# A change to a kernel

A Trainium2 kernel in Tile. Each change is traced through the code before it is run; then its result is given, and at the end why.

## The inputs

From the reference program:

~~~python
D_MODEL = 1024
BATCH = 1
SEQ = 2048
DEPTH = 1
CHUNK = 64
HEAD_DIM = 64
SGU_BLOCK = 128
A_GROUPS = 4
A_WIDTH = A_GROUPS * HEAD_DIM
B_HEADS = 6
B_WIDTH = B_HEADS * HEAD_DIM
DECAY_LORA = 64
AAA_LORA = 64
MV_LORA = 32
C_HEADS = 6
C_WIDTH = C_HEADS * HEAD_DIM
LEFT_CHUNKS = 8
BAND = (LEFT_CHUNKS + 1) * CHUNK
REL_CLIP = 256
MIX_WIDTH = A_WIDTH + B_WIDTH + C_WIDTH
A_COLS = 3 * A_WIDTH
B_SHIFT_COLS = 3 * B_WIDTH + DECAY_LORA + AAA_LORA
B_COLS = B_SHIFT_COLS + B_WIDTH
C_COLS = 4 * C_WIDTH
PROJ_COLS = A_COLS + B_COLS + C_COLS
DEEPNORM_ALPHA = (2 * DEPTH) ** 0.25
DEEPNORM_BETA = (8 * DEPTH) ** -0.25
LN_EPS = 1e-5
GN_EPS = 64e-5
kernel_name = 'hybrid_sgu_rwkv7_chunkattn_deepnorm'
_first_inputs = setup_inputs
_narrow_inputs = setup_inputs
~~~

The reference program's inputs, by name, type and shape:

~~~text
x: float32 [1, 2048, 1024]
c: float32 [1, 1024]
w_ada: float32 [1, 1024, 3072]
b_ada: float32 [1, 3072]
w_in: float32 [1, 1024, 3968]
sgu_ln_g: float32 [1, 256]
sgu_ln_b: float32 [1, 256]
w_spatial: float32 [1, 4, 128, 128]
b_spatial: float32 [1, 4, 128]
mu_shift: float32 [1, 1280]
w_decay0: float32 [1, 384]
w_decay2: float32 [1, 64, 384]
a0: float32 [1, 384]
a2: float32 [1, 64, 384]
k_k: float32 [1, 384]
k_a: float32 [1, 384]
r_k: float32 [1, 6, 64]
lnx_g: float32 [1, 384]
lnx_b: float32 [1, 384]
v0: float32 [0, 384]
v1: float32 [0, 384, 32]
v2: float32 [0, 32, 384]
rel_bias: float32 [1, 6, 513]
w_out: float32 [1, 1024, 1024]
ln_g: float32 [1, 1024]
ln_b: float32 [1, 1024]
~~~

## The kernel

This version passes the check below. Parts that the changes do not touch are left out, as marked.

~~~python
import math
from contextlib import ExitStack
import concourse.bass as bass
import concourse.tile as tile
from concourse import mybir
from concourse._compat import with_exitstack
F32 = mybir.dt.float32
F32R = mybir.dt.float32r
AF = mybir.ActivationFunctionType
ALU = mybir.AluOpType
AX = mybir.AxisListType
T = 2048
D = 1024
KT = 8
U = 512
NU = T // U
HALF = 2
C = 64
NOSYNC = mybir.DependencyInfo(mybir.DependencyClass.NoSync, mybir.DependencyReason.DATA)
NC8 = U // C
# ... lines 21 to 35 stand in the diff
NCST = 514
# ... lines 37 to 43 stand in the diff
        self.port = [0.0, 0.0]
        self.dma = 0.0
        self.pending = {e: [] for e in ("DVE", "ACT", "POOL", "SP")}
        self.order = {e: [] for e in self.pending}
# ... lines 48 to 53 stand in the diff
        self.tiles[name] = [[], s[-bufs] if len(s) >= bufs else None, s[-1] if s else None, None]
        s.append(name)
    def slot_done(self, tag, bufs):
        s = self.slots.get(tag, [])
        return len(s) < bufs or all(self.done(o) for o, _, _ in self.tiles[s[-bufs]][0])
    def done(self, o):
# ... lines 60 to 64 left out
    def box(ap):
        sh = tuple(ap.tensor.shape)
# ... lines 67 to 73 left out
    def access(self, op, ap, write):
        name = ap.tensor.name
        t = self.tiles.setdefault(name, [[], None, None, None])
        if t[1] is not None:
            for o, _, _ in self.tiles[t[1]][0]:
                (op.same if o.eng == op.eng != "SP" else op.deps).append(o)
            t[1] = None
        if t[3] is None:
            t[3] = op
            if t[2] and self.tiles[t[2]][3] is not op and self.tiles[t[2]][3]:
                op.first.append(self.tiles[t[2]][3])
        elif t[3] is not op:
            op.first.append(t[3])
        b = self.box(ap)
        bank = bass.MemoryType.PSUM in str(ap.space).upper()
        for o, w, c in t[0]:
            if bank and o.eng != op.eng:
                op.deps.append(o)
            elif (w or write) and o is not op:
                if o.eng == op.eng != "SP":
                    op.same.append(o)
                elif b[0] < c[1] and c[0] < b[1] and b[2] < c[3] and c[2] < b[3]:
                    op.deps.append(o)
        t[0].append((op, write, b))
        if len(t[0]) > 60:
            t[0][:] = [x for x in t[0] if x[1] or not self.done(x[0])]
    def add(self, eng, kind, ins, extra=()):
        op = Op()
        op.eng, op.ins, op.prio, op.seq, op.start, op.end, op.port, op.nbytes = eng, ins, self.prio, self.seq, None, None, False, 0
        self.seq += 1
        op.deps, op.first, op.same, op.lat = list(extra), [], [], self.SEM
# ... lines 105 to 111 left out
        size = lambda a: math.prod([int(n) for _, n in a.ap][1:]) if len(a.ap) > 1 else 1
        n = max([size(a) for a in outs + ins_] or [1])
        psum = lambda a: str(a.space).upper().find(bass.MemoryType.PSUM) >= 0
        ps = any(psum(a) for a in ins_ + outs)
# ... lines 116 to 118 left out
        if eng == "DVE":
            if kind in ("tensor_copy", "tensor_scalar"):
                fast = not ps and n > 1
# ... lines 122 to 126 left out
            else:
# ... lines 128 to 130 left out
                op.port = len(wide) > 1 or (len(wide) == 1 and len(cols) > 0 and not ps)
# ... lines 132 to 142 left out
        elif eng == "SP":
            u = 0.43
            op.nbytes = 4 * math.prod([int(c) for _, c in outs[0].ap])
# ... lines 146 to 148 left out
        else:
            self.pending[eng].append(op)
        return op
    def pe(self, op, kind, ins_, outs):
        while any(d.end is None for d in op.deps + op.first + op.same):
            assert self.step(1e9), "the tensor engine waits for ever"
        t = max([self.free["PE"]] + [d.end + d.lat for d in op.deps])
        n = math.prod([int(c) for _, c in outs[0].ap][1:])
# ... lines 157 to 164 left out
        elif mode == (128, 128):
            c = 2 * max(n * 0.00083, 0.112)
        else:
            c = max(2 * (0.00083 * n + 0.00083 * m) / ((128 // mode[0]) * (128 // mode[1]) if 32 not in mode else 4), 0.048)
            if mode == (64, 64):
                c *= 2
# ... lines 171 to 176 stand in the diff
        best = None
        for e, p in self.pending.items():
            c = None
            for o in p:
                if any(d.end is None for d in o.deps) or any(d.end is None for d in o.first) or any(d.end is None for d in o.same):
                    continue
                r = max([0.0] + [d.end + d.lat for d in o.deps] + [d.start for d in o.first])
                r = max(r, self.free[e])
                late = r - (0.25 if o.prio >= 5 else 0.0)
                k = (max(late, self.free[e]), -o.prio, o.seq)
# ... lines 187 to 200 left out
        if o.eng == "SP":
# ... lines 202 to 205 left out
        o.deps = o.first = o.same = ()
        self.order[o.eng].append(o)
# ... lines 208 to 220 left out
class Engine:
    def __init__(self, model, eng, name):
        self.m, self.e, self.n = model, eng, name
    def __getattr__(self, kind):
        f = getattr(self.e, kind)
        def call(*a, **k):
            r = f(*a, **k)
            self.m.add(self.n, "pow" if ALU.pow in a else kind, r.ins)
            return r
        return call
# ... lines 231 to 237 stand in the diff
    nc = tc.nc
    md = Model(tc)
    PE, V, A, G, SP = (Engine(md, e, n) for e, n in ((nc.tensor, "PE"), (nc.vector, "DVE"), (nc.scalar, "ACT"), (nc.gpsimd, "POOL"), (nc.sync, "SP")))
    pool = ctx.enter_context(tc.tile_pool(name="sb", bufs=1))
    psum = ctx.enter_context(tc.tile_pool(name="ps", bufs=1, space=bass.MemoryType.PSUM))
    dram = ctx.enter_context(tc.tile_pool(name="dr", bufs=1, space=bass.MemoryType.DRAM))
    cnt = [0]
    def sb(shape, tag, bufs=1, dt=F32):
        cnt[0] += 1
        t = pool.tile(shape, dt, tag=tag, bufs=bufs, name=f"{tag}_{cnt[0]}")
        md.alloc(t, tag, bufs)
        return t
    def dr(shape, tag, bufs=1):
        cnt[0] += 1
        t = dram.tile(shape, F32, tag=tag, bufs=bufs, name=f"{tag}_{cnt[0]}")
        md.alloc(t, tag, bufs)
        return t
    BANKS = dict(pj=2, at=1, rwp=1, rc=1, sc=1)
    def ps(tag, shape=(128, 512)):
        cnt[0] += 1
        t = psum.tile(list(shape), F32, tag=tag, bufs=BANKS[tag], name=f"{tag}_{cnt[0]}")
        md.alloc(t, "ps_" + tag, BANKS[tag])
        return t
    def pj():
        return ps("pj")
    def at():
        return ps("at")
    def rwp():
        return ps("rwp")
# ... lines 267 to 272 left out
    def mm(o, l, r, start=True, stop=True):
        i = PE.matmul(o, l, r, start=start, stop=stop)
        in_order(i.ins)
        return i.ins
    def tr(o, i, idn):
        in_order(PE.transpose(o, i, idn).ins)
    def R(*aps, banks=()):
# ... lines 280 to 287 stand in the diff
    cent = kc[:, K_CENT:K_CENT + 128]
# ... lines 289 to 316 stand in the diff
            room = sb([128, U], tag, bufs=bufs)
        SP.dma_start(room, xt[k * 128:(k + 1) * 128, u * U:(u + 1) * U])
        return room
    def h_tile(k, u, h, x_t):
# ... lines 321 to 327 stand in the diff
        last_v[0] = V.tensor_tensor(lo, x_t, hi.bitcast(F32), ALU.subtract).ins.name
        h[0].append(hi)
        h[1].append(lo)
    omu = sb([128, 40], "omu")
    V.tensor_scalar(omu[:, 0:34], pvt[:, P_MULO:P_MULO + 34], -1.0, 1.0, ALU.mult, ALU.add)
    hp = sb([128, 3, 6], "hp")
    for p in range(3):
        b = P_PAIR + p * N_PAIR
        V.tensor_scalar(hp[:, p, 0:1], pvt[:, b + 3:b + 4], 0.5, None, ALU.mult)
        V.tensor_scalar(hp[:, p, 1:2], pvt[:, b + 4:b + 5], 0.5, None, ALU.mult)
        V.tensor_scalar(hp[:, p, 2:3], pvt[:, b + 5:b + 6], 0.5, None, ALU.mult)
        V.tensor_scalar(hp[:, p, 3:4], pvt[:, b + 5:b + 6], -1.0, None, ALU.mult)
        V.tensor_scalar(hp[:, p, 4:5], pvt[:, b + 6:b + 7], 0.5, None, ALU.mult)
        V.tensor_scalar(hp[:, p, 5:6], pvt[:, b + 6:b + 7], -0.5, 1.0, ALU.mult, ALU.add)
    tts = [sb([128, NC8, 2, C], f"tt{n}") for n in range(2)]
    for t in tts:
# ... lines 344 to 349 left out
    kcar = [dr([128, U], f"kcar{p}") for p in range(3)]
    vcar = [dr([128, U], f"vcar{p}") for p in range(3)]
    ydr = [[dr([128, U], f"y{m}_{u}") for u in range(NU)] for m in range(KT)]
    done = set()
    held, let_go = {}, set()
# ... lines 355 to 357 left out
    def take(tag, key):
        held.setdefault(tag, []).append(key)
# ... lines 360 to 362 left out
        while not all(k in done for k in keys):
            yield None
    def next_h(u):
        h = ([], [])
        wide = [sb([128, 2, U], "wr", bufs=2) for _ in range(2)]
        xs = [h_load(k, u, wide[k // 2][:, k % 2] if k < 4 else None) for k in range(6)]
        def step(k):
            h_tile(k, u, h, xs[k])
            if 3 < k < 6:
                xs.append(h_load(k + 2, u))
            if k == KT - 1:
# ... lines 374 to 377 left out
    def keep(g, hi, lo):
        kept[g] = dr([128, 2, KT, 128], f"win{g}")
        for n, parts in enumerate((hi, lo)):
            m = KT // len(parts)
            for i, z in enumerate(parts):
                SP.dma_start(kept[g][:, n, i * m:(i + 1) * m], z.bitcast(F32))
    def raw_w(g):
        wr = sb([128, KT, 128], "wr", bufs=2)
        SP.dma_start(wr, win[g])
        return wr
    def split_w(g, wr):
        wl = sb([128, KT, 128], "wl", bufs=2, dt=F32R)
        wh = sb([128, KT, 128], "wh", bufs=2, dt=F32R)
        if g in kept:
            SP.dma_start(wh.bitcast(F32), kept[g][:, 0])
            SP.dma_start(wl.bitcast(F32), kept[g][:, 1])
            return wh, wl
        A.copy(wh, wr)
# ... lines 396 to 409 stand in the diff
                yield None
            take(tag, key)
        hh, hl = hcur[0]
        pts = {}
        pend = [(k, i) for k in range(KT) for i in range(len(items))]
        while pend:
            for k, i in pend:
                (evac, key, _, _), (wh, wl) = items[i]
                if R(wh, wl, hh[k], hl[k], banks=() if i in pts else ("pj",))():
# ... lines 419 to 423 left out
            if i not in pts:
                pts[i] = pj()
            left = sum(z == i for _, z in pend)
            mm(pts[i], wh[:, k, :], hh[k], left == KT - 1, False)
            mm(pts[i], wh[:, k, :], hl[k], False, False)
            mm(pts[i], wl[:, k, :], hh[k], False, not left)
            if not left:
                got[key] = evac(pts[i])
                done.add(key)
            if then and not sum(z == k for z, _ in pend):
# ... lines 434 to 440 stand in the diff
        yield from until(*keys)
        yield R(*[got[k] for k in keys])
    def mixer(slot, mucol, tag, bufs):
        def ev(pt):
            m = pvt[:, mucol:mucol + 1]
            o = sb([128, U], tag, bufs=bufs)
            A.activation(o, pt, AF.Copy, scale=omu[:, mucol - P_MULO:mucol - P_MULO + 1])
            V.scalar_tensor_tensor(o[:, 1:U], pt[:, 0:U - 1], m, o[:, 1:U], ALU.mult, ALU.add)
            V.scalar_tensor_tensor(o[:, 0:1], lastc[:, slot:slot + 1], m, o[:, 0:1], ALU.mult, ALU.add)
# ... lines 450 to 452 left out
    def gater(tag, bufs):
        def ev(pt):
            o = sb([128, U], tag, bufs=bufs)
            A.activation(o, pt, AF.Tanh, scale=0.5)
            V.scalar_tensor_tensor(o, o, 1.0, pt, ALU.add, ALU.mult)
            return o
        return ev
    def copier(tag, bufs, scale=1.0):
        def ev(pt):
            o = sb([128, U], tag, bufs=bufs)
            A.activation(o, pt, AF.Copy, scale=scale)
            return o
        return ev
    def widen(cols, tag, bufs=1):
# ... lines 467 to 473 left out
    def store_y(m, u, o):
        SP.dma_start(ydr[m][u], o)
        done.add(("y", m, u))
# ... lines 477 to 479 left out
    def rwkv_prep(p, u, before):
        yield from need(("lo", u), ("k", p, u), ("r", p, u), ("v", p, u))
        lo, k, r, v = (got[n] for n in (("lo", u), ("k", p, u), ("r", p, u), ("v", p, u)))
        b = P_PAIR + p * N_PAIR
        col = lambda i: pvt[:, b + i:b + i + 1]
        hcol = lambda i: hp[:, p, i:i + 1]
        lm = lora_t[:, p * 128:(p + 1) * 128]
        yield R(lo, banks=("rwp", "at"))
        pz, pa = rwp(), at()
        mm(pz, lm[0:64], lo[0:64, :])
        mm(pa, lm[64:128], lo[64:128, :])
        thz = sb([128, U], "ra")
        A.activation(thz, pz, AF.Tanh, bias=hcol(0), scale=0.5)
        tha = sb([128, U], "rb")
        A.activation(tha, pa, AF.Tanh, bias=hcol(1), scale=0.5)
        V.tensor_scalar(thz, thz, 1.0, None, ALU.add)
        ls = sb([128, U], "rc", bufs=2)
        for c in range(NC8):
            cs = slice(c * C, (c + 1) * C)
            V.tensor_tensor_scan(ls[:, cs], ones1.to_broadcast([128, C]), thz[:, cs], 0.0, ALU.mult, ALU.add)
# ... lines 500 to 502 left out
        A.activation(e1[:, :, 1:C + 1], c3(ls), AF.Exp, scale=-EHALF)
        V.tensor_copy(pend, e1[:, :, C])
        e2 = sb([128, U], "ra")
        A.activation(e2, ls, AF.Exp, scale=EHALF)
        bk = sb([128, NC8, 2, C], "bk")
        lr = sb([128, NC8, 2, 2, C], "lr", bufs=2)
        sq = sb([128, U], "rc", bufs=2)
        A.activation(sq, k, AF.Square, scale=col(5))
        kp = sb([128, U], "rd")
        A.activation(kp, tha, AF.Identity, bias=hcol(5), scale=hcol(4))
# ... lines 513 to 518 left out
        yield R(sq, banks=("rwp",))
        pn = rwp()
        for i in range(4):
            mm(pn[:, 2 * i:2 * i + 2], sq[:, i * 128:(i + 1) * 128], bo2)
        rn = sb([128, 8], "rn", bufs=2)
        V.tensor_scalar(rn, pn[:, 0:8], 1e-24, None, ALU.max)
        V.reciprocal(rn, rn)
        big = widen(rn, "rc", 2)
        yield R(big, banks=("rwp",))
        prn = spread(big, rwp())
        t2 = sb([128, U], "rc", bufs=2)
        V.scalar_tensor_tensor(t2, k, hcol(2), prn, ALU.mult, ALU.mult)
        V.tensor_tensor(t2, t2, e2, ALU.mult)
        for h in range(2):
            q = HS[h]
            V.scalar_tensor_tensor(bk[q, :, h, :], c3(tha[q]), 1.0, c3(t2[q]), ALU.add, ALU.mult)
        gb = sb([128, NC8, 2, C], "gb", bufs=2)
        for c0 in range(0, NC8, 4):
            yield R(bk, lr, banks=("rwp", "at"))
            pg = rwp(), at()
            for c in range(4):
                for h in range(2):
                    q = HS[h]
                    mm(pg[h][:, c * 128:(c + 1) * 128].rearrange("p (s t) -> p s t", s=2), bk[q, c0 + c].rearrange("p s t -> p (s t)"),
                       lr[q, c0 + c, :, h, :])
            for h in range(2):
                for q, o in ((HS[h], gb[HS[h], c0:c0 + 4]), (OS[h], lr[OS[h], c0:c0 + 4, :, h, :])):
                    V.tensor_tensor(o, pg[h][q].rearrange("p (c s t) -> p c s t", c=4, s=2),
# ... lines 547 to 549 left out
        nd = dr([4, NC8, 32, 32], "nd", 2)
        td = dr([32, 32, 32], "td", 2)
        gt = sb([128, NC8, C], "rc", bufs=2)
        V.transpose(gt, gb[:, :, 0, :])
        for q in range(4):
            SP.dma_start(nd[q].rearrange("c t s -> t c s"), gt[32 * q:32 * q + 32, :, 32 * (q % 2):32 * (q % 2) + 32])
        ns = sb([128, 32, 32], "ns")
        for j in range(4):
            SP.dma_start(ns[32 * j:32 * j + 32].rearrange("p t s -> p (t s)"), nd.rearrange("q c t s -> (q c) (t s)"))
        V.memset(ns.rearrange("p t s -> p (t s)")[:, 0:1024:33], 1.0)
        ti = sb([128, 8, 32], "ti")
        SP.dma_start(ti.rearrange("p j i -> p (j i)"), cst[:, K_T0:K_T0 + 256])
        G.tensor_tensor(bk.rearrange("p c s t -> p c (s t)"), bk.rearrange("p c s t -> p c (s t)"),
                        pend.unsqueeze(2).to_broadcast([128, NC8, 2 * C]), ALU.mult)
        rk = sb([128, U], "rc", bufs=2)
        V.scalar_tensor_tensor(rk, r, col(7), kp, ALU.mult, ALU.mult)
        yield R(rk, banks=("rwp",))
        pbn = rwp()
        mm(pbn, ones_b, rk)
# ... lines 569 to 573 left out
        unit[p, u] = dict(p=p, u=u, bk=bk, lr=lr, gb=gb, v=v, bon=bon, pend=pend, ns=ns, ti=ti, td=td)
        done.add(("sent", p, u))
    def rwkv_solve(s):
        p, u, gb, ns, ti, td = (s[n] for n in ("p", "u", "gb", "ns", "ti", "td"))
        yield R(ns, ti)
        pr = sb([128, 8 * 32], "pr")
        for i in range(1, 32):
            prv = pr[:, 0:8 * (i + 1)].rearrange("p (j s) -> p j s", j=8)
            V.tensor_tensor(prv, ti[:, :, 0:i + 1],
                            ns[:, i, 0:i + 1].unsqueeze(1).to_broadcast([128, 8, i + 1]), ALU.mult)
            V.tensor_reduce(ti[:, :, i], prv, AX.X, ALU.add)
# ... lines 585 to 594 left out
        tn = sb([128, NC8, 32], "pr")
# ... lines 596 to 598 left out
        yield R(tn, banks=("rwp",))
# ... lines 600 to 604 left out
        xx = sb([128, NC8, 32], "pr")
# ... lines 606 to 608 left out
        yield R(xx, banks=("rwp",))
# ... lines 610 to 621 left out
        yield R(bk, banks=("rwp", "at"))
# ... lines 623 to 630 left out
        yield R(v, banks=("rwp",))
# ... lines 632 to 649 left out
        yg = sb([128, U], "pg")
        sq = sb([128, U], "pq")
# ... lines 652 to 667 left out
                pr1 = ps("rc")
# ... lines 669 to 687 left out
    def rwkv_post(s):
# ... lines 689 to 693 left out
        yield R(sq, banks=("rwp",))
# ... lines 695 to 697 left out
        rn = sb([128, 8], "rn2", bufs=2)
        rsq(rn, pn[:, 0:8], 1.0 / 64, 64e-5)
        big = widen(rn, "pq")
        yield R(big, banks=("rwp",))
# ... lines 702 to 712 left out
    def attn_unit(p, u):
# ... lines 714 to 720 left out
        yield R(v, banks=("at",))
# ... lines 722 to 725 left out
        A.copy(vt.rearrange("p i d -> p (i d)"), pt)
        kp = None
        if u > 0:
            kp = sb([128, U], "ck_in", bufs=3), sb([128, 4, 128], "vt", bufs=3)
            SP.dma_start(kp[0], kcar[p])
            SP.dma_start(kp[1].rearrange("p i d -> p (i d)"), vcar[p])
        if u < NU - 1:
            SP.dma_start(kcar[p], k)
            SP.dma_start(vcar[p], vt.rearrange("p i d -> p (i d)"))
# ... lines 735 to 738 left out
        def scores(i):
            bl = blocks(i)
            nb = len(bl)
            s = ps("sc", (128, 1536))
            seg = ([], [])
            for h in range(2):
# ... lines 745 to 747 left out
                while n < nb:
# ... lines 749 to 751 left out
                    seg[h].append((h, base + n * 128, n, m))
# ... lines 753 to 760 left out
            def products(todo):
                for h, c0, n, m in todo:
                    qq = slice(64 * h, 64 * h + 64)
                    src, j = bl[n]
                    ins = mm(s[:, c0:c0 + m * 128], q[qq, i * 128:(i + 1) * 128], src[0][qq, j * 128:(j + m) * 128])
                return ins
            products(order[:-1] if common else order)
            if common:
                md.prio, pr0 = 7, md.prio
                mark = sb([128, 2], "nm", bufs=4)
                first = A.copy(mark[:, 0:1], s[:, 896:897]).ins.name
                md.prio = pr0
            def rest():
                if common:
                    tc.add_manual_dep(products(order[-1:]), first, SYNC, reason="one bank, two row tiles")
            return s, rest, mark if common else None
        def softmax(i, h, s):
# ... lines 778 to 782 left out
            V.tensor_tensor_reduce(pe[:, 0:nb * 128], s[:, c0:c0 + nb * 128], bias[h][:, off:NKEY], -1.0, 3e38,
                                   ALU.add, ALU.min, nm[:, 0:1])
            A.activation(pe[:, 0:nb * 128], pe[:, 0:nb * 128], AF.Exp, bias=nm[:, 0:1], scale=-1.0,
# ... lines 786 to 790 left out
        yield R(k, q, *(kp or ()), banks=("sc",))
# ... lines 792 to 796 left out
        for i in range(4):
            bl = blocks(i)
            nb = len(bl)
            if i < 3:
                yield R(banks=("sc",))
# ... lines 802 to 806 left out
            for h in (1, 0):
                yield R(pe[h], banks=("at",))
                pt = at()
# ... lines 810 to 812 left out
                A.copy(pT[:, h, 0:m, :].rearrange("p n q -> p (n q)"), pt[:, 0:m * 128])
            if nb == 5:
                yield R(banks=("at",))
                pt = at()
# ... lines 817 to 821 left out
            yield R(pT, vt, *([kp[1]] if kp else []), banks=("at",))
            po = at()
            for b in range(nb):
                src, j = bl[b]
                for h in range(2):
                    mm(po[64 * h:64 * h + 64, 0:128], src[1][:, j, 64 * h:64 * h + 64], pT[:, h, b, :], b == 0, b == nb - 1)
# ... lines 828 to 832 left out
        yield R(big, banks=("at",))
        pri = spread(big, at())
# ... lines 835 to 837 left out
    def sgu_unit(j, u):
# ... lines 839 to 841 left out
        yield R(v, banks=("at",))
        pt = at()
        for i in range(4):
            mm(pt[:, i * 128:(i + 1) * 128], v[:, i * 128:(i + 1) * 128], cent)
        vn = sb([128, 4, 2, 64], "tmp", bufs=2)
        A.copy(vn.rearrange("p i g d -> p (i g d)"), pt)
# ... lines 848 to 850 left out
        rn = sb([128, 8], "rna", bufs=2)
        V.tensor_reduce(rn, sq, AX.X, ALU.add)
        rsq(rn, rn, 1.0 / 64, 1e-5)
        V.tensor_tensor(vn8, vn8, rn.unsqueeze(2).to_broadcast([128, 8, 64]), ALU.mult)
        yield R(vn, banks=("at",))
        pt = at()
        for i in range(4):
            for g in range(2):
                mm(pt[64 * g:64 * g + 64, i * 128:(i + 1) * 128], vn[:, i, g, :], wsm[:, 2 * j + g, :])
        s = sb([128, U], "tmp", bufs=2)
        V.scalar_tensor_tensor(s.rearrange("p (i t) -> p i t", i=4), pt.rearrange("p (i t) -> p i t", i=4),
                               pvt[:, P_SGU + j:P_SGU + j + 1],
                               bst[:, j, :].unsqueeze(1).to_broadcast([128, 4, 128]), ALU.mult, ALU.add)
        G.tensor_tensor(s, s, uu_t, ALU.mult)
        V.scalar_tensor_tensor(gs, s, 0.5, gs, ALU.mult, ALU.mult)
# ... lines 866 to 877 stand in the diff
        return lo
    later, firsts, ahead = [], set(), []
    def load_later(o, i):
        d = SP.dma_start(o, i)
        if later:
            tc.add_manual_dep(d.ins, later[0], SYNC, reason="behind the modulation")
            md.byname[d.ins.name].deps.append(md.byname[later[0]])
    def begin():
        b = P_PAIR
        first = [(G_LO, lo_ev, ("lo", 0), "lo"),
                 (G_K, mixer(2, b + 1, "bk_in", 2), ("k", 0, 0), "bk_in"),
                 (G_R, mixer(1, b, "br_in", 2), ("r", 0, 0), "br_in"),
# ... lines 890 to 901 stand in the diff
        def halves(*tags):
            return [sb([128, 4, 128], t, bufs=n, dt=dt) for t, n, dt in tags]
        def split(t, m):
            n = m // len(t)
            return [z[:, i * (KT // m):(i + 1) * (KT // m)] for z in t for i in range(n)]
        def rows(t):
            return [z[:, 0] for z in split(t, KT)]
        def load(t, src):
            m = KT // len(t)
            for n, z in enumerate(t):
                SP.dma_start(z, src[:, n * m:(n + 1) * m])
        homes = [whole("wh", 2, F32R) + whole("wl", 2, F32R)]
        homes.append([halves(("h32", 2, F32R), ("h32", 2, F32R)), halves(("bias", 2, F32R), ("bias", 2, F32R))])
# ... lines 915 to 920 stand in the diff
                raw = whole("wr", 2)[0]
            else:
                raw = halves(*[(("ck_in", "tmp", "rc")[n % 5 - 2], (3, 2, 2)[n % 5 - 2], F32)] * 2)
            load(raw, win[first[n][0]])
            m = max(len(raw), len(homes[n][0]))
            hi, lo, z = (split(t, m) for t in (*homes[n], raw))
            for i in range(m):
                A.copy(hi[i], z[i])
                V.tensor_tensor(lo[i], z[i], hi[i].bitcast(F32), ALU.subtract)
            ws.append([rows(t) for t in homes[n]])
        def stage(n):
            n %= 6
            if n < 3:
                return whole("pT" if n == 2 else "gb", 1 if n == 2 else 2)[0]
            tag = ("bon", "gate", "gateb")[n - 3]
            return halves((tag, 2, F32), (tag, 2, F32))
        h = ([], [])
        hcur.append(h)
        wa, xs, pend = {}, {}, [(n, k) for k in range(KT) for n in range(len(first))]
# ... lines 940 to 946 stand in the diff
        def modulate():
# ... lines 948 to 966 stand in the diff
        def multiply():
            left = [KT] * len(first)
            while pend:
                for n, k in pend:
# ... lines 971 to 977 stand in the diff
                mm(pts[n], wh[k], h[0][k], left[n] == KT, False)
                mm(pts[n], wh[k], h[1][k], False, False)
                left[n] -= 1
                mm(pts[n], wl[k], h[0][k], False, left[n] == 0)
                for n in range(len(first)):
                    _, ev, key, tag = first[n]
                    if key not in done and not sum(left[3:6] if n in (3, 4, 5) else left[n:n + 1]):
                        take(tag, key)
                        got[key] = ev(pts[n])
                        done.add(key)
                yield True
            done.add("begun")
        return modulate(), multiply()
    def groups():
        for u in range(NU):
            for w in ORDER[u]:
                p, first_of = int(w[1]), u and w == ORDER[u][0]
                if w[0] == "B":
                    b = P_PAIR + p * N_PAIR
                    yield G_K + p, mixer(2 + 3 * p, b + 1, "bk_in", 2), ("k", p, u), "bk_in", 2, None
                    yield G_R + p, mixer(1 + 3 * p, b + 0, "br_in", 2), ("r", p, u), "br_in", 2, None
                    yield G_VB + p, mixer(3 + 3 * p, b + 2, "bv_in", 2), ("v", p, u), "bv_in", 2, None
                elif w[0] == "G":
                    yield G_GB + p, gater("gateb", 2), ("gb", p, u), "gateb", 2, None
                elif w[0] == "C":
# ... lines 1003 to 1009 stand in the diff
                        yield *gate, "same"
                    yield G_V + p, copier("cv_in", 2), ("av", p, u), "cv_in", 2, None
                    yield G_U + p, copier("cq_in", 2), ("au", p, u), "cq_in", 2, None
                    if not first_of:
                        yield *gate, ("next" if w == ORDER[u][-1] and u + 1 < NU else None)
                    else:
# ... lines 1016 to 1021 left out
    def projections():
# ... lines 1023 to 1025 left out
        for n, (g, evac, key, tag, bufs, what) in enumerate(todo):
            raws.append(raw(n + 2))
            cur, wr = ws, raws.pop(0)
            more = todo[n + 1][5] if n + 1 < len(todo) else None
            if more != "same" and n + 1 < len(todo):
                ws = split_w(todo[n + 1][0], wr)
            item = (evac, key, tag, bufs), cur
            if more == "next":
                pair = item
            elif what == "next":
                yield from proj([pair, item], next_h(key[2] + 1))
            else:
                if n + 1 == len(todo):
# ... lines 1039 to 1046 stand in the diff
    lora_t = sb([128, 384], "lora")
    wsm = sb([128, 4, 128], "wsm")
    bst = sb([128, 2, 128], "bst")
    def tables():
        yield from until("fetched")
        load_later(lora_t, lora)
        load_later(wsm, wst)
        wmask = sb([128, 128], "ti")
        load_later(wmask, cst[:, K_WM:K_WM + 128])
        for g in range(4):
            V.tensor_tensor(wsm[:, g, :], wsm[:, g, :], wmask, ALU.mult)
        load_later(bst, bsb)
# ... lines 1059 to 1061 left out
        yield R(onesq, wsm, banks=("at",))
        pb = at()
        for j in range(2):
            for g in range(2):
                mm(pb[64 * g:64 * g + 64, j * 128:(j + 1) * 128], onesq, wsm[:, 2 * j + g, :])
        for j in range(2):
            V.scalar_tensor_tensor(bst[:, j, :], pb[:, j * 128:(j + 1) * 128], pvt[:, P_SGU + 2 + j:P_SGU + 3 + j], bst[:, j, :], ALU.mult, ALU.add)
        done.add("tables")
    def prepare():
        yield from until("tables")
        for n, (p, u) in enumerate(uorder):
# ... lines 1073 to 1078 left out
            done.add(("late", p, u))
    def solves():
        for p, u in uorder:
            yield from until(("sent", p, u))
            yield from rwkv_solve(unit[p, u])
            done.add(("solved", p, u))
    def chains():
        for p, u in uorder:
            yield from until(("late", p, u), ("solved", p, u))
            yield from rwkv_chain(unit[p, u])
            done.add(("chain", p, u))
            yield from rwkv_post(unit[p, u])
            done.add(("post", p, u))
    def attention():
# ... lines 1093 to 1097 left out
        done.add("attended")
    def gating():
        yield from until("tables")
        for u in range(NU):
            for w in ORDER[u]:
                if w[0] == "A":
                    yield from sgu_unit(int(w[1]), u)
        done.add("gated")
    def drive(streams):
        gens = [[g, True, prio] for g, prio in streams]
        idle = 0.0
        while gens:
            md.advance()
            moved = False
            for e in list(gens):
                if e[1] is not None and e[1] is not True and not e[1]():
                    continue
                t0 = md.now
                md.prio = e[2]
# ... lines 1117 to 1122 left out
                if e[1] is not None or md.now > t0:
# ... lines 1124 to 1127 left out
            else:
                md.wait()
                idle += 0.05
                assert idle < 200, "no stream can go on"
        md.finish()
    wo = {}
    def split_out(n, k2, homes):
        wr = sb([128, 2, U], "wr", bufs=2)
        SP.dma_start(wr, wout[:, k2:k2 + 2, n * 512:(n + 1) * 512])
        V.tensor_tensor(wr, wr, g1[0][:, n * 512:(n + 1) * 512].unsqueeze(1).to_broadcast([128, 2, U]), ALU.mult)
        for k in (k2, k2 + 1):
            hi, lw = homes[2 * k], homes[2 * k + 1]
            A.copy(hi, wr[:, k - k2, :])
            (V if k % 2 else G).tensor_tensor(lw, wr[:, k - k2, :], hi.bitcast(F32), ALU.subtract)
            wo[n, k] = hi, lw
    g1 = []
    def early_out():
        yield from until(("late",) + uorder[-1], ("solved",) + uorder[-1])
        g1.append(sb([128, D], "ns"))
        for n0 in range(2):
            yield R(banks=("rwp",))
            pt = rwp()
            for n in range(4):
                gcol = sb([128, 128], "ti" if n % 2 else "pr")
                V.tensor_copy(gcol, mod[:, 16 + 4 * n0 + n:17 + 4 * n0 + n].to_broadcast([128, 128]))
                yield R(gcol)
                tr(pt[:, n * 128:(n + 1) * 128], gcol, ident)
            A.copy(g1[0][:, n0 * 512:(n0 + 1) * 512], pt)
        homes = []
        for tag, bufs in (("bk", 1), ("gb", 2)):
            t = sb([128, 2, U], tag, bufs=bufs, dt=F32R)
            homes += [t[:, 0], t[:, 1]]
        for tag, bufs in (("bk_in", 2), ("br_in", 2), ("bv_in", 2), ("rc", 2), ("ra", 1), ("rb", 1), ("rd", 1), ("e1", 1)):
            homes += [sb([128, U], tag, bufs=bufs, dt=F32R) for _ in range(bufs)]
        for k2 in range(0, KT, 2):
            split_out(1, k2, homes)
            yield R(homes[2 * k2 + 1])
        done.add("wo1")
    early, ln_t, open_t = [], [], []
    def load_y(t, last):
        u, i = t // 4, t % 4
        yr = sb([128, KT, 128], "wr", bufs=2)
        for k in range(KT):
            SP.dma_start(yr[:, k, :], ydr[k][u][:, i * 128:(i + 1) * 128])
        yh = sb([128, KT, 128], "wh", bufs=2, dt=F32R)
        yl = sb([128, KT, 128], "wl", bufs=2, dt=F32R)
        V.tensor_copy(yh, yr)
        V.tensor_tensor(yl, yr, yh.bitcast(F32), ALU.subtract)
        if t < 2:
            xr = [sb([128, 512], "lo" if t else "h32", bufs=2) for _ in range(2)]
# ... lines 1178 to 1180 left out
        stt = sb([128, D // w, 6], "bns", bufs=3)
        row = slice(t * 128, (t + 1) * 128)
        for n in range(2):
            SP.dma_start(xr[n], x[row, n * 512:(n + 1) * 512])
        open_t.append((row, xr, stt, w))
        return yh, yl, xr, stt, w
    def matmuls(y, parts):
        yh, yl, xr, stt, w = y
        for n, c0, m in parts:
            yield R(yh, yl, banks=("pj",))
            pt = pj()[:, 0:m]
            for k in range(KT):
                yield R(*wo[n, k])
                woh, wol = (z[:, c0:c0 + m] for z in wo[n, k])
                mm(pt, yh[:, k, :], woh, k == 0, False)
                mm(pt, yh[:, k, :], wol, False, False)
                mm(pt, yl[:, k, :], woh, False, k == KT - 1)
            o = xr[n][:, c0:c0 + m]
            V.scalar_tensor_tensor(o, o, ALPHA, pt, ALU.mult, ALU.add)
            for j in range(0, m, w):
                V.bn_stats(stt[:, (n * 512 + c0 + j) // w, :], o[:, j:j + w])
    def finish():
# ... lines 1203 to 1208 left out
        for c in range(0, D, w):
            cs = slice(c, c + w)
            o = xr[c // 512][:, c % 512:c % 512 + w]
            A.activation(o, o, AF.Identity, bias=rstd[:, 1:2], scale=rstd[:, 0:1])
            V.tensor_tensor(o, o, ln_t[0][:, 0, cs], ALU.mult)
            (G if w == 512 or c % 512 else V).tensor_tensor(o, o, ln_t[0][:, 1, cs], ALU.add)
            SP.dma_start(out[row, cs], o)
    def outputs():
        yield from projections()
        homes = []
        for k in range(KT):
            homes += [sb([128, U], f"hh{k}", dt=F32R), sb([128, U], f"hl{k}", dt=F32R)]
        yield from until("wo1")
        there = lambda t: all(("y", m, t // 4) in done for m in range(KT))
        last = T // 128 - 1
        right, left = (1, 0, 512), (0, 0, 512)
        early.append(load_y(1, False))
        for k2 in range(0, KT, 2):
            split_out(0, k2, homes)
# ... lines 1228 to 1230 left out
        for t in range(last + 1):
# ... lines 1232 to 1239 left out
            if t == 1:
                yield from until("attended", "gated")
                ln_t.append(sb([128, 2, D], "lr", bufs=2))
                SP.dma_start(ln_t[0][:, 0], lng.partition_broadcast(128))
                SP.dma_start(ln_t[0][:, 1], lnb.partition_broadcast(128))
                finish()
            if t:
                finish()
    modulate, multiply = begin()
    drive([(modulate, 8), (multiply, 8), (tables(), 3), (chains(), 7), (solves(), 2), (prepare(), 4), (attention(), 5), (gating(), 5), (early_out(), 1), (outputs(), 6)])
def _layout(inp):
# ... lines 1251 to 1261 stand in the diff
    for p in range(3):
        s = slice(128 * p, 128 * p + 128)
        cols = [mu[0:384][s], mu[384:768][s], mu[768:1152][s]]
        cols += [f(n)[0].reshape(-1)[s] for n in ("w_decay0", "a0", "k_k", "k_a", "r_k", "lnx_g", "lnx_b")]
        for i, cc in enumerate(cols):
            pv[:, P_PAIR + p * N_PAIR + i] = cc
    for j in range(2):
        s = slice(128 * j, 128 * j + 128)
        pv[:, P_SGU + j] = f("sgu_ln_g")[0][s]
        pv[:, P_SGU + 2 + j] = f("sgu_ln_b")[0][s]
    cst = np.zeros((128, K_T0 + 256), np.float32)
    i = np.arange(128)
    same = (i[:, None] // 64) == (i[None, :] // 64)
    cst[:, K_ID:K_ID + 128] = np.eye(128)
    cst[:, K_CENT:K_CENT + 128] = np.eye(128) - same / 64.0
    cst[:, K_ONES:K_ONES + 128] = same
    sidx, tidx = i[:, None] % 64, np.arange(64)[None, :]
    cst[:, K_MASK:K_MASK + 64] = sidx < tidx
    cst[:, K_MASK + 64:K_MASK + 128] = sidx <= tidx
    cst[:, K_WM:K_WM + 128] = i[:, None] <= i[None, :]
    t0 = np.zeros((128, 8, 32), np.float32)
# ... lines 1283 to 1285 left out
    cst[:, K_T0:K_T0 + 256] = t0.reshape(128, 256)
    cst[:64, K_B2] = 1.0
    cst[64:, K_B2 + 1] = 1.0
    lora = np.concatenate([f("w_decay2")[0], f("a2")[0]], axis=0)
    wst = np.ascontiguousarray(f("w_spatial")[0].transpose(2, 0, 1))
    bsb = np.ascontiguousarray(np.repeat(f("b_spatial")[0], 64, axis=0).reshape(2, 128, 128).transpose(1, 0, 2))
    qi, ki = np.arange(128)[:, None], np.arange(640)[None, :]
# ... lines 1293 to 1301 stand in the diff
    import concourse.tile as _tile
    from concourse.bass_utils import run_bass_kernel_spmd as _run
    nc = _bacc.Bacc("TRN2", target_bir_lowering=False, num_devices=1)
    laid = _layout(inputs)
    arrays, args = {}, []
    for name in _INS:
        a = _np.ascontiguousarray(laid[name])
        arrays[f"in_{name}_dram"] = a
        args.append(nc.dram_tensor(f"in_{name}_dram", a.shape, mybir.dt.from_np(a.dtype), kind="ExternalInput").ap())
    args.append(nc.dram_tensor("out_0_dram", (T, D), F32, kind="ExternalOutput").ap())
# ... lines 1312 to 1314 left out
    return r.results[0]["out_0_dram"].reshape(1, T, D)
~~~

## The check

Each version is built for the chip and then run in the instruction-level simulator with its race detector on. The run must end, and the outputs must be finite and agree with the reference within bounds. A version can fail by a data race, a semaphore race, a deadlock, NaN or inf, wrong values, a read of memory that it has not written, or a refusal by the build. The simulator fills memory that was never written with NaN and refuses most reads of bytes that still belong to an earlier tile. Tile gives a tile its slot at its first write; tiles of one tag take their slots in the order in which the code first writes them, while other ready work may be reordered; a deadlock over slots is found when the kernel is built.

## Change 1, to the kernel above

~~~diff
--- before.py
+++ after.py
@@ -21,15 +21,15 @@
 NKEY = 640
 SYNC = mybir.DependencyInfo(mybir.DependencyClass.Sync, mybir.DependencyReason.DATA)
 LJ = 5
-NEW = [2, 1, 1, 1, 1, 1, 0, 0]
+NEW = [2, 2, 1, 1, 1, 1, 0, 0]
 XT = [("pexp", 2), ("pexp", 2), ("rb", 1), ("rd", 1), ("e1", 1), ("br_in", 2), ("bv_in", 2), ("cq_in", 2)]
 EHALF = 0.6065306597126334 / 2
 ALPHA = 2.0 ** 0.25
 G_U, G_V, G_G = 0, 2, 4
 G_R, G_K, G_VB, G_LO, G_GB = 6, 9, 12, 15, 16
 G_Q, G_KC, G_VC, G_GC = 19, 22, 25, 28
-P_C, P_BADA, P_MULO = 0, 8, 32
-P_PAIR, N_PAIR = 33, 10
+P_BADA, P_MULO = 0, 24
+P_PAIR, N_PAIR = 25, 10
 P_SGU = P_PAIR + 3 * N_PAIR
 NPV = P_SGU + 4
 K_ID, K_CENT, K_ONES, K_MASK, K_B2, K_WM, K_T0 = 0, 128, 256, 384, 512, 514, 642
@@ -37,7 +37,7 @@
 class Op:
     __slots__ = ("eng", "ins", "dur", "lat", "deps", "prio", "seq", "start", "end", "port", "nbytes", "first", "same")
 class Model:
-    SEM = 0.045
+    SEM, WIN = 0.045, 3.413
     def __init__(self, tc):
         self.tc = tc
         self.free = dict(PE=0.0, DVE=0.0, ACT=0.0, POOL=0.0, SP=0.0)
@@ -48,6 +48,7 @@
         self.tiles, self.slots, self.byname = {}, {}, {}
         self.prio, self.seq = 0, 0
         self.mode, self.last_mm = None, None
+        self.busy = {}
     def alloc(self, ap, tag, bufs):
         s = self.slots.setdefault(tag, [])
         name = ap.tensor.name
@@ -171,6 +172,12 @@
         if mode != self.mode:
             t += 0.095
         self.mode = mode
+        w = int(t / self.WIN)
+        if self.busy.get(w - 1, 0.0) < 0.65 * self.WIN:
+            c *= 2
+        edge = (w + 1) * self.WIN
+        self.busy[w] = self.busy.get(w, 0.0) + min(t + c, edge) - t
+        self.busy[w + 1] = self.busy.get(w + 1, 0.0) + max(t + c - edge, 0.0)
         op.start, op.end, op.lat = t, t + c, 0.21
         self.free["PE"] = t + c
     def step(self, t):
@@ -231,7 +238,7 @@
 @with_exitstack
 def kernel_body(
     ctx: ExitStack, tc: tile.TileContext,
-    x: bass.AP, xt: bass.AP, wada: bass.AP, win: bass.AP, wout: bass.AP, pv: bass.AP,
+    x: bass.AP, xt: bass.AP, crow: bass.AP, wada: bass.AP, win: bass.AP, wout: bass.AP, pv: bass.AP,
     cst: bass.AP, lora: bass.AP, wst: bass.AP, bsb: bass.AP, btab: bass.AP,
     lng: bass.AP, lnb: bass.AP, out: bass.AP,
 ):
@@ -280,8 +287,12 @@
         names = [a.tensor.name for a in aps]
         return lambda: (all(md.done(o) for n in names for o, w, _ in md.tiles[n][0] if w)
                         and all(md.slot_done("ps_" + b, BANKS[b]) for b in banks))
+    scb = sb([128, D], "ns")
+    md.prio = 10
+    SP.dma_start(scb, crow.partition_broadcast(128))
     pvt = sb([128, NPV], "pvt")
     SP.dma_start(pvt, pv)
+    md.prio = 8
     kc = sb([128, NCST], "kc")
     SP.dma_start(kc, cst[:, 0:NCST])
     ident = kc[:, K_ID:K_ID + 128]
@@ -289,28 +300,24 @@
     ones_b = kc[:, K_ONES:K_ONES + 128]
     mask = kc[:, K_MASK:K_MASK + 128]
     bo2 = kc[:, K_B2:K_B2 + 2]
-    thc = sb([128, 8], "rn", bufs=2)
-    A.activation(thc, pvt[:, P_C:P_C + 8], AF.Tanh, scale=0.5)
-    sc = sb([128, 8], "sc")
-    V.scalar_tensor_tensor(sc, thc, 1.0, pvt[:, P_C:P_C + 8], ALU.add, ALU.mult)
-    V.tensor_scalar(sc, sc, 0.5, None, ALU.mult)
+    md.prio = 10
+    thc = sb([128, D], "wl", bufs=2)
+    A.activation(thc, scb, AF.Tanh, scale=0.5)
+    V.scalar_tensor_tensor(scb, thc, 1.0, scb, ALU.add, ALU.mult)
+    scd = dr([128, D], "scd")
+    bada = sb([128, 24], "bada")
+    V.tensor_scalar(bada[:, 8:24], pvt[:, P_BADA + 8:P_BADA + 24], 1.0, None, ALU.add)
+    V.tensor_copy(bada[:, 0:8], pvt[:, P_BADA:P_BADA + 8])
     mod = sb([128, 24], "mod")
-    V.tensor_scalar(mod[:, 8:24], pvt[:, P_BADA + 8:P_BADA + 24], 1.0, None, ALU.add)
-    V.tensor_copy(mod[:, 0:8], pvt[:, P_BADA:P_BADA + 8])
+    md.prio = 0
     ones1 = sb([128, 1], "ones1")
     G.memset(ones1, 1.0)
-    def mod_acc(w, tag="macc", bufs=2):
-        acc = sb([128, 128], tag, bufs=bufs)
-        V.tensor_scalar(acc, w[0], sc[:, 0:1], None, ALU.mult)
-        for k in range(1, KT):
-            V.scalar_tensor_tensor(acc, w[k], sc[:, k:k + 1], acc, ALU.mult, ALU.add)
-        return acc
-    def mod_col(pm, acc=None, w=None):
-        if w:
-            for k in range(KT):
-                mm(pm, w[k], sc[:, k:k + 1], k == 0, k == KT - 1)
-        else:
-            mm(pm, acc, ones1)
+    def mod_col(v, w, c):
+        first = bada[:, v:v + 1]
+        for n, z in enumerate(w):
+            m = z.shape[1]
+            V.tensor_tensor_reduce(z, z, c[:, n * m:(n + 1) * m], 0.5, first, ALU.mult, ALU.add, mod[:, v:v + 1])
+            first = mod[:, v:v + 1]
     def h_load(k, u, room=None):
         if room is None:
             tag, bufs = ("h32", 2) if u else XT[k]
@@ -321,7 +328,7 @@
         hi = sb([128, U], f"hh{k}", dt=F32R)
         lo = sb([128, U], f"hl{k}", dt=F32R)
         A.activation(hi, x_t, AF.Identity, bias=mod[:, k:k + 1], scale=mod[:, 8 + k:9 + k])
-        if u and k % 2:
+        if k % 2:
             V.tensor_scalar(x_t, x_t, mod[:, 8 + k:9 + k], mod[:, k:k + 1], ALU.mult, ALU.add)
         else:
             A.activation(x_t, x_t, AF.Identity, bias=mod[:, k:k + 1], scale=mod[:, 8 + k:9 + k])
@@ -396,14 +403,6 @@
         G.tensor_tensor(wl, wr, wh.bitcast(F32), ALU.subtract)
         keep(g, [wh], [wl])
         return wh, wl
-    def flush_accs():
-        if accs and R(*[acc for _, acc in accs], banks=("pj",))():
-            pm = pj()
-            for n, (b, acc) in enumerate(accs):
-                mod_col(pm[:, n:n + 1], acc)
-            b = accs[0][0]
-            V.tensor_tensor(mod[:, b:b + len(accs)], pm[:, 0:len(accs)], mod[:, b:b + len(accs)], ALU.add)
-            accs.clear()
     def proj(items, then=None):
         for (_, key, tag, bufs), _ in items:
             while not room(tag, bufs):
@@ -434,7 +433,6 @@
                 then(k)
             if len(pend) % 2:
                 yield True
-        flush_accs()
         yield True
     got = {}
     def need(*keys):
@@ -866,12 +864,16 @@
         store_y(j, u, gs)
         free(*keys)
     unit = {}
-    accs = []
-    def gate_cols(b0):
-        for b in (b0, b0 + 1):
-            w = sb([128, KT, 128], "wr", bufs=2)
-            SP.dma_start(w, wada[b])
-            accs.append((b, mod_acc([w[:, k, :] for k in range(KT)])))
+    gate_t = []
+    def gate_cols(bs):
+        if not gate_t:
+            gate_t.extend(sb([128, D], "wr", bufs=2) for _ in range(2))
+            SP.dma_start(gate_t[0], scd)
+        for b in bs:
+            SP.dma_start(gate_t[1], wada[b])
+            pr0, md.prio = md.prio, 1
+            mod_col(b, [gate_t[1]], gate_t[0])
+            md.prio = pr0
     def lo_ev(pt):
         lo = mixer(0, P_MULO, "lo", 2)(pt)
         A.activation(lo[0:64], lo[0:64], AF.Tanh)
@@ -890,12 +892,12 @@
                  (G_VB, mixer(3, b + 2, "bv_in", 2), ("v", 0, 0), "bv_in"),
                  (G_KC, copier("ck_in", 3), ("ck", 0, 0), "ck_in"),
                  (G_VC, copier("cv_in", 2), ("cv", 0, 0), "cv_in"),
-                 (G_Q, copier("cq_in", 2, 0.125), ("cq", 0, 0), "cq_in")]
+                 (G_Q, copier("cq_in", 2, 0.125), ("cq", 0, 0), "cq_in"),
+                 (G_GC, gater("gate", 2), ("cg", 0, 0), "gate")]
         firsts.update(z[2] for z in first)
         pts = [pj(), pj(), rwp()]
         sc3 = ps("sc", (128, 1536))
-        pts += [sc3[:, n * 512:(n + 1) * 512] for n in range(3)] + [ps("rc")]
-        pm = at()
+        pts += [sc3[:, n * 512:(n + 1) * 512] for n in range(3)] + [ps("rc"), at()]
         def whole(tag, bufs=1, dt=F32, parts=1):
             t = sb([128, parts * KT, 128], tag, bufs=bufs, dt=dt)
             return [[t[:, p * KT:(p + 1) * KT]] for p in range(parts)]
@@ -915,6 +917,7 @@
         homes += [whole("lr", 2, F32R, 2) for _ in range(2)]
         homes += [whole(t0, 1, F32R) + whole(t1, 1, F32R) for t0, t1 in (("sv", "sav"), ("bt", "bk"))]
         homes.append([halves(("vt", 3, F32R), ("vt", 3, F32R)), halves(("vt", 3, F32R), ("ra", 1, F32R))])
+        homes.append([halves(("pg", 1, F32R), ("pq", 1, F32R)), halves(("bk_in", 2, F32R), ("cv_in", 2, F32R))])
         ws = []
         def weights(n):
             if n % 5 < 2:
@@ -940,7 +943,7 @@
         def fetch(j):
             for i in range(2):
                 wa[j, i] = stage(2 * j + i)
-                load(wa[j, i], wada[j + 8 * i])
+                load(wa[j, i], wada[j + 8 * i].rearrange("p (k q) -> p k q", q=128))
             xs[j] = h_load(j, 0)
             for _ in range(NEW[j]):
                 weights(len(ws))
@@ -948,19 +951,17 @@
             for j in range(3):
                 fetch(j)
             for j in range(KT):
-                acc = mod_acc(rows(wa[j, 1]), ("pr", "ti", "macc", "pg")[j % 4], 2 if j % 4 == 2 else 1)
-                yield R(*wa[j, 0], sc, mod)
-                mod_col(pm[:, j:j + 1], w=rows(wa[j, 0]))
-                yield R(acc)
-                mod_col(pm[:, j + 8:j + 9], acc=acc)
+                for i in range(2):
+                    mod_col(j + 8 * i, [z.rearrange("p k q -> p (k q)") for z in wa[j, i]], scb)
+                yield R(mod)
                 md.prio = 9
-                V.tensor_tensor(mod[:, j:16:8], pm[:, j:16:8], mod[:, j:16:8], ALU.add)
                 h_tile(j, 0, h, xs[j])
                 md.prio = 8
                 if j == LJ:
                     later.append(last_v[0])
                 if j + 3 < KT:
                     fetch(j + 3)
+            SP.dma_start(scd, scb)
             done.add("fetched")
             md.prio = 8
             ahead.append(begin_ahead())
@@ -971,7 +972,12 @@
                     if n < len(ws) and k < len(h[0]) and R(h[0][k], h[1][k], ws[n][0][k], ws[n][1][k])():
                         break
                 else:
-                    yield None
+                    if len(h[0]) < 4 and R(tts[0])():
+                        zero = tts[0].rearrange("p c h t -> p (c h t)")
+                        mm(pts[-1][:, 0:128], zero[:, 0:128], zero[:, 128:256])
+                        yield True
+                    else:
+                        yield None
                     continue
                 pend.remove((n, k))
                 wh, wl = ws[n]
@@ -1003,7 +1009,7 @@
                     yield G_KC + p, copier("ck_in", 3), ("ck", p, u), "ck_in", 2, None
                     yield G_VC + p, copier("cv_in", 2), ("cv", p, u), "cv_in", 2, None
                     yield G_Q + p, copier("cq_in", 2, 0.125), ("cq", p, u), "cq_in", 2, None
-                    yield G_GC + p, gater("gate", 2), ("cg", p, u), "gate", 2, ((u, p) if u in (1, 2) and p < 2 else None)
+                    yield G_GC + p, gater("gate", 2), ("cg", p, u), "gate", 2, (range(16 + 3 * p, min(19 + 3 * p, 24)) if u == 2 else None)
                 else:
                     gate = G_G + p, gater("gate", 2), ("ag", p, u), "gate", 2
                     if first_of:
@@ -1039,8 +1045,7 @@
                     early.append(load_y(0, False))
                 yield from proj([item])
                 if what and what != "same":
-                    u, p = what
-                    gate_cols(16 + 4 * (u - 1) + 2 * p)
+                    gate_cols(what)
     ORDER = [z.split() for z in ("B0 C0 G0 B1 G1 C1 A0 B2 C2 G2 A1", "A1 C0 B0 G0 C1 B1 G1 C2 B2 G2 A0",
                                  "A0 C0 B0 G0 C1 B1 G1 C2 B2 G2 A1", "A1 B0 G0 B1 C0 G1 B2 A0 C1 G2 C2")]
     uorder = [(int(w[1]), u) for u in range(NU) for w in ORDER[u] if w[0] == "B"]
@@ -1251,11 +1256,10 @@
     import numpy as np
     f = lambda n: np.asarray(inp[n])
     x = f("x")[0]
-    wada = np.ascontiguousarray(f("w_ada")[0].reshape(8, 128, 24, 128).transpose(2, 1, 0, 3))
+    wada = np.ascontiguousarray(f("w_ada")[0].T).reshape(24, 128, 1024)
     win = np.ascontiguousarray(f("w_in")[0].reshape(8, 128, 31, 128).transpose(2, 1, 0, 3))
     wout = np.ascontiguousarray(f("w_out")[0].reshape(8, 128, 1024).transpose(1, 0, 2))
     pv = np.zeros((128, NPV), np.float32)
-    pv[:, P_C:P_C + 8] = f("c")[0].reshape(8, 128).T
     pv[:, P_BADA:P_BADA + 24] = f("b_ada")[0].reshape(24, 128).T
     mu = f("mu_shift")[0]
     pv[:, P_MULO] = mu[1152:1280]
@@ -1293,9 +1297,9 @@
     idx = np.clip(qi + 512 - ki, -256, 256) + 256
     dead = ((qi < 64) & (ki >= 576)) | ((qi >= 64) & (ki < 64))
     btab = np.ascontiguousarray(np.where(dead[None], np.float32(-1e30), f("rel_bias")[0][:, idx]))
-    return dict(x=x, xt=np.ascontiguousarray(x.T), wada=wada, win=win, wout=wout, pv=pv, cst=cst, lora=lora, wst=wst, bsb=bsb, btab=btab,
+    return dict(x=x, xt=np.ascontiguousarray(x.T), crow=f("c")[0], wada=wada, win=win, wout=wout, pv=pv, cst=cst, lora=lora, wst=wst, bsb=bsb, btab=btab,
                 lng=f("ln_g")[0], lnb=f("ln_b")[0])
-_INS = ["x", "xt", "wada", "win", "wout", "pv", "cst", "lora", "wst", "bsb", "btab", "lng", "lnb"]
+_INS = ["x", "xt", "crow", "wada", "win", "wout", "pv", "cst", "lora", "wst", "bsb", "btab", "lng", "lnb"]
 def kernel(**inputs):
     import numpy as _np
     import concourse.bacc as _bacc
~~~

### Trace

1. The diff in order.
- Constants: `NEW` sums to 8; `P_C` goes, so `P_MULO`=24, `P_PAIR`=25.
- `Model`: `WIN`, `busy`; matmul cost doubles after a window that was less than 65% busy.
- Arguments: `crow` added.
- Prologue: `scb` (tag `ns`, 4 KiB), `thc` (tag `wl`), `scd` (DRAM), `bada`; `sc`, `mod_acc` and tag `macc` go. `mod_col` becomes a DVE reduction.
- `h_tile`: odd k uses DVE at u=0 too.
- `flush_accs`, `accs` go; `gate_cols` holds two `wr` tiles.
- `begin`: eighth group `G_GC`, `pts[7]=at()`, homes in `pg`, `pq`, `bk_in`, `cv_in`; `wada` load rearranged.
- `modulate` and `multiply`: no `pm`; dummy matmuls into `pts[-1]`.
- `groups`, `projections`, `_layout`, `_INS`: matching edits.

2. Parameter columns. `NPV` = 25+30+4 = 59. `omu` takes `pvt[:, 24:58]`, 34 columns, and `mixer` subtracts `P_MULO`. `_layout` uses the same names, and `P_BADA`=0 fills 0..23. No printed use of `P_C` remains. The indices agree.

3. Modulation arithmetic. `wada` is now `w_ada.T` as (24,128,1024): tile v has output 128v+p on partition p and all inputs along the free axis. `scb` ends as (tanh(c/2)+1)·c on every partition; the factor 0.5 in `tensor_tensor_reduce` makes it silu. The passing softmax uses the same argument order: scale, start value, op0, op1, accumulator. `first` is `bada[:, v]`, which carries the +1 for columns 8..23 as the old `mod` did. For two halves (m=512), trip 0 starts at `bada`, trip 1 at `mod[:, v]`; `c[:, 0:512]` then `c[:, 512:1024]` match the halves. Start value and accumulator are then one address: is it read stale? The pointer scalar reads what the previous DVE instruction accumulated, which the Trainium skill's DVE page says needs a semaphore; Tile tracks this RAW and emits it. Inputs are all SBUF fp32 from partition 0, and the in-place output has equal positions. `[P,1]` scalars are legal on that engine.

4. Who writes `mod` before its readers? `h_tile(j)` reads j and 8+j, written by the two `mod_col` calls just above. Columns 16..23 come from `range(16+3p, min(19+3p,24))` at u=2: 16-18, 19-21, 22-23, all eight. `early_out` reads them after the last unit at u=3 is late and solved, so the writes are earlier in code.

5. Tag `ns`. `scb` is last read by `SP.dma_start(scd, scb)`, before `done.add("fetched")`. `prepare` waits on "tables", which waits on "fetched", so the next `ns` tile is first written later in code. `thc` is the first of two `wl` slots, `homes[0]` the second, and the third needs only `thc`'s finished read. No cycle.

6. Tag `wr`. `gate_t` fills both slots from C0 of u=2 to C2 of u=2. Would another `wr` tile be first written between? `raw_w` is for groups not in `kept`; `split_w` keeps each group it splits, so by u=2 each group has been split at u=0 or u=1. `raw` itself is left out. `next_h(2)` precedes C0 and `next_h(3)` follows at A1; `load_y` and `split_out` are later. Nothing printed interleaves.

7. New homes. `pg`, `pq`: one 2 KiB slot each, next used in `rwkv_chain`, long after. `bk_in`: home 7 takes one slot, the k(0,0) evacuation the other; k(1,0) waits on home 7's reads, which end in `multiply`. `cv_in` is alike. `raw` for n=7: 7%5=2, `ck_in`, two of three slots, one still unused and one recycled from n=2 whose reads are already emitted. `homes` has 8 entries, `NEW` sums to 8, `first` has 8. Banks: 2+1+3+1+1 = 8, one per group. Space falls: `macc` and `sc` leave, 96 bytes come.

8. Dummy matmul. It has start=True into `pts[7]` columns 0:128 while `len(h[0]) < 4`. Could it wipe a real partial sum of group 7? The skill's PSUM page says `first_mm` clears the bank's bits, so on a chip that would give wrong values silently. Real work there needs `n < len(ws)`, so 8 weights. Emitted weights are 5 after the first three fetches, then 6, 7, 8 after j=0, 1, 2. At the eighth, `len(h[0])`=3, so a window exists in code. It also needs `R` true for ws[7], whose DMA follows fetch 3's, fetch 4's and fetch 5's own 1 MiB `wada` loads. `h_tile(3)` needs only fetch 3's `wada` and two DVE passes of about 1 µs. So h reaches 4 well before ws[7] is ready; the issue order is settled by the model at build, and it closes by that margin. The first real matmul, start=True at `left==KT`, overwrites the zeros, and PE matmuls run in program order.

9. Dummy operand. `tts[0]` has 1024 columns, of which 256 are read. Its fill is in the left-out lines after `for t in tts:`, so coverage cannot be checked; Tile orders the read after the writes, which stand earlier in the code.

10. Bank `at` held by `pts[7]` beyond "fetched". `tables` asks `slot_done`, which looks only at emitted operations; between k=6 and k=7 it can be true. If `pb` were written then, it would wait on an evacuation behind it on PE: a deadlock. `tables` stands after `multiply` in `drive` and advances past it only when `multiply` yields None, that is until h[7] is ready. In that time `wsm` must land behind queued DMAs and be masked four times on DVE at priority 3; h[7] needs three short operations at priority 9. After that `multiply` yields True until "begun". For `attention`, the cg key, which `attn_unit` needs before it asks for the bank, appears only with group 7's own evacuation. It closes by an explicit wait: `tables` passes `until("begun")` before it asks for the bank, and `attention` waits for "tables".

11. `gate_t[0]` reads `scd` after its store; both are DMAs through a tracked DRAM tile, so the completion wait exists. `cg` for (0,0) enters `firsts`, and `gate` staging tiles are read before its evacuation.

12. Forecast: no certain fault is found. The riskiest new access is the dummy write into `pts[-1]`, closed by `len(h[0]) < 4` together with ws[7] arriving last; next is the `at` bank, where a build deadlock would be the failure. A pass is expected.

Verdict before the run: it passes the check (chance of passing: 71 in 100).

### Result

The version passed the check.

## Why change 1 passed

A near version deadlocked:

~~~text
DeadlockException: Deadlock detected!
Tile wr_666_3273 (needed by I-3274, InstDMACopy from kernel.py::234) is waiting for a slot of tag 'wr' of pool 'sb' (bufs=2); all of that tag's slots are held by wr_664_3264, wr_665_3265.
If the tiles on a line above must be live at the same time, raise bufs= for their tag or give some of them another tag.
  line 1311, in kernel: with _tile.TileContext(nc, schedule_with_timeline_sim=True) as tc:
~~~

From that version to this one:

~~~diff
--- before.py
+++ after.py
@@ -22,5 +22,5 @@
 SYNC = mybir.DependencyInfo(mybir.DependencyClass.Sync, mybir.DependencyReason.DATA)
 LJ = 5
-NEW = [2, 1, 1, 1, 1, 1, 1, 0]
+NEW = [2, 2, 1, 1, 1, 1, 0, 0]
 XT = [("pexp", 2), ("pexp", 2), ("rb", 1), ("rd", 1), ("e1", 1), ("br_in", 2), ("bv_in", 2), ("cq_in", 2)]
 EHALF = 0.6065306597126334 / 2
@@ -329,5 +329,5 @@
         lo = sb([128, U], f"hl{k}", dt=F32R)
         A.activation(hi, x_t, AF.Identity, bias=mod[:, k:k + 1], scale=mod[:, 8 + k:9 + k])
-        if u and k % 2:
+        if k % 2:
             V.tensor_scalar(x_t, x_t, mod[:, 8 + k:9 + k], mod[:, k:k + 1], ALU.mult, ALU.add)
         else:
@@ -973,5 +973,10 @@
                         break
                 else:
-                    yield None
+                    if len(h[0]) < 4 and R(tts[0])():
+                        zero = tts[0].rearrange("p c h t -> p (c h t)")
+                        mm(pts[-1][:, 0:128], zero[:, 0:128], zero[:, 128:256])
+                        yield True
+                    else:
+                        yield None
                     continue
                 pend.remove((n, k))
@@ -1005,5 +1010,5 @@
                     yield G_VC + p, copier("cv_in", 2), ("cv", p, u), "cv_in", 2, None
                     yield G_Q + p, copier("cq_in", 2, 0.125), ("cq", p, u), "cq_in", 2, None
-                    yield G_GC + p, gater("gate", 2), ("cg", p, u), "gate", 2, (range(16 + 3 * p, min(19 + 3 * p, 24)) if u == 1 else None)
+                    yield G_GC + p, gater("gate", 2), ("cg", p, u), "gate", 2, (range(16 + 3 * p, min(19 + 3 * p, 24)) if u == 2 else None)
                 else:
                     gate = G_G + p, gater("gate", 2), ("ag", p, u), "gate", 2
~~~

The easiest place to break is tag `wr`, which has two slots. `gate_cols` takes both with `gate_t.extend(sb([128, D], "wr", bufs=2) for _ in range(2))`. `gate_t[0]` is read at every later call, so it stays live across C0, C1 and C2 of one u. Any other `wr` tile first written in that span gets no slot before the last of those reads, which stands later in the code; in the near version that wait never ended.

The line that keeps it right is the condition `if u == 2`. `split_w` ends with `keep(g, [wh], [wl])`, and a group in `kept` is reloaded straight into `wh` and `wl`. By u=2 every group has had an earlier pass, and `next_h` lies outside the span.

The near version had `u == 1`. Its message names `wr_664` and `wr_665` as holders and `wr_666` as waiting. Between tile 3265 and tile 3273 there is room for seven instructions: one `scd` load, plus a load and a reduction for each of columns 16, 17 and 18. That fits the first `gate_cols` call. The DMA I-3274 is then likely the `raw_w` load of a group that `begin` loaded itself and that was not yet in `kept`. Which group it was is not printed, because `raw` and `begin_ahead` are left out. The slot rule comes from the message.

On a chip. No chip run of this version is shown, and a pass in the simulator leaves that open.

The trace in hindsight. Step 6 decided it: it named the held `wr` pair, the first pass through `kept`, and both neighbouring `next_h` calls. It rested on the left-out `raw`.

One false detail is in step 8: "`h_tile(3)` needs only fetch 3's `wada` and two DVE passes". It also needs `xs[3]`, loaded by `h_load(3, 0)`. That load still precedes the weights of fetches 3, 4 and 5, so the conclusion stands.

Step 8 closed by guessed timing, and step 9 rested on the left-out fill of `tts`. The pass settles these for the built schedule: no wiped partial sum outside the bounds, no NaN from `tts`, no deadlock on `at`. Another schedule is not run.

To carry over. When a tile pair that fills a tag is held across several generator steps, list each tile of that tag first written in between, and check at which pass of the loop those loads have ended.
